# A change to a kernel

A Trainium2 kernel in raw Bass. Each change is traced through the code before it is run; then its result is given, and at the end why.

## The inputs

From the reference program:

~~~python
D_MODEL = 1024
BATCH = 1
SEQ = 1024
DEPTH = 1
N_MEM = 256
ML_HEADS = 4
ML_DIM = 1024
ML_HEAD_DIM = ML_DIM // ML_HEADS
ML_CHUNK = 128
HG_EXPAND = 128
HG_DIM = 1024
HG_HEADS = HG_DIM // HG_EXPAND
HG_VDIM = HG_DIM // HG_HEADS
HG_CHUNK = 64
X_HEADS = 4
X_HEAD_DIM = D_MODEL // X_HEADS
D_FF = 2816
CONV_W = 3
EPS = 1e-6
IN_SPLITS = (2 * ML_DIM, ML_DIM, ML_DIM, 4 * ML_HEADS,
             HG_DIM, HG_DIM, HG_DIM, HG_DIM, HG_DIM,
             D_MODEL, D_MODEL)
IN_DIM = 4 * ML_DIM + 4 * ML_HEADS + 5 * HG_DIM + 2 * D_MODEL
kernel_name = "hybrid_mlstm_hgrn2_gated_merge_encoder"
_drawn_inputs = setup_inputs
def setup_inputs(seed: int = 0) -> dict:
    key = jax.random.key(seed)
    ks = jax.random.split(key, 26)
    f32 = jnp.float32
    def nrm(k, shape, scale):
        return jax.random.normal(k, shape, f32) * scale
    def gain(k, shape):
        return 1.0 + 0.02 * jax.random.normal(k, shape, f32)
    fbias_mask = jnp.array([0.0, 1.0, 0.0, 1.0], f32)[:, None]
    ml_gate_b = (fbias_mask * jnp.linspace(3.0, 6.0, ML_HEADS, dtype=f32)[None, :])[None] \
        + nrm(ks[6], (DEPTH, 4, ML_HEADS), 0.1)
    return {
        "x": nrm(ks[0], (BATCH, SEQ, D_MODEL), 1.0),
        "mem": nrm(ks[1], (BATCH, N_MEM, D_MODEL), 1.0),
        "norm_mix_g": gain(ks[2], (DEPTH, D_MODEL)),
        "w_in": nrm(ks[3], (DEPTH, D_MODEL, IN_DIM), D_MODEL ** -0.5),
        "ml_conv_w": nrm(ks[4], (DEPTH, CONV_W, 2 * ML_DIM), CONV_W ** -0.5),
        "ml_conv_b": nrm(ks[5], (DEPTH, 2 * ML_DIM), 0.02),
        "ml_gate_b": ml_gate_b,
        "ml_norm_g": gain(ks[7], (DEPTH, ML_DIM)),
        "hg_lb": nrm(ks[8], (2, DEPTH + 1, HG_DIM), 0.1),
        "hg_norm_g": gain(ks[9], (DEPTH, HG_DIM)),
        "w_branch_m": nrm(ks[10], (DEPTH, ML_DIM, D_MODEL), ML_DIM ** -0.5),
        "w_branch_h": nrm(ks[11], (DEPTH, HG_DIM, D_MODEL), HG_DIM ** -0.5),
        "w_out": nrm(ks[12], (DEPTH, D_MODEL, D_MODEL), D_MODEL ** -0.5),
        "norm_x_g": gain(ks[13], (DEPTH, D_MODEL)),
        "norm_mem_g": gain(ks[14], (DEPTH, D_MODEL)),
        "w_q_x": nrm(ks[15], (DEPTH, D_MODEL, D_MODEL), D_MODEL ** -0.5),
        "w_kv_x": nrm(ks[16], (DEPTH, D_MODEL, 2 * D_MODEL), D_MODEL ** -0.5),
        "w_o_x": nrm(ks[17], (DEPTH, D_MODEL, D_MODEL), D_MODEL ** -0.5),
        "norm_ffn_g": gain(ks[18], (DEPTH, D_MODEL)),
        "w_up": nrm(ks[19], (DEPTH, D_MODEL, 2 * D_FF), D_MODEL ** -0.5),
        "ffn_conv_w": nrm(ks[20], (DEPTH, CONV_W, D_FF), CONV_W ** -0.5),
        "ffn_conv_b": nrm(ks[21], (DEPTH, D_FF), 0.02),
        "w_down": nrm(ks[22], (DEPTH, D_FF, D_MODEL), D_FF ** -0.5),
        "norm_final_g": gain(ks[23], (D_MODEL,)),
    }
def setup_inputs(seed=0):
    import zlib
    import numpy as np
    out = dict(_drawn_inputs(seed))
    spreads = {}
    factors = {'norm_mix_g': 3.933,
     'ml_conv_b': 64.0,
     'ml_norm_g': 21.671,
     'hg_lb': 8.0,
     'hg_norm_g': 8.0,
     'norm_x_g': 8.0,
     'norm_mem_g': 8.0,
     'norm_ffn_g': 14.424,
     'ffn_conv_b': 19.316,
     'norm_final_g': 8.441}
    for name, (base, spread) in spreads.items():
        noise = np.random.default_rng([zlib.crc32(name.encode()), seed]).standard_normal(out[name].shape)
        drawn = base * np.exp(spread * noise) if base else spread * noise
        out[name] = __import__('jax').numpy.asarray(drawn.astype(out[name].dtype))
    for name, factor in factors.items():
        out[name] = (out[name] * factor).astype(out[name].dtype)
    return out
~~~

## The kernel

This version passes the check below. Parts that the changes do not touch are left out, as marked.

~~~python
from contextlib import ExitStack
import concourse.bass as bass
from concourse import mybir
ALU = mybir.AluOpType
ACT = mybir.ActivationFunctionType
F32 = mybir.dt.float32
F32R = mybir.dt.float32r
U8 = mybir.dt.uint8
AX_X = mybir.AxisListType.X
P = 128
D = 1024
T = 1024
M = 256
KT = D // P
NT = T // P
HALF = T // 2
BC = 256
# ... lines 18 to 21 left out
LEVELS = 7
ROWS = 36
# ... lines 24 to 26 left out
class Blk:
    def __init__(self, base, i=0, step=0):
        self.base, self.i, self.step = base, i, step
        self.slot = base % 2
    def ahead(self, k):
        return Blk(self.base + k, self.i, self.step)
    def count(self, k=0):
        return self.i * self.step + (self.base + 1 + k) if self.step else self.base + 1 + k
    def slot_dmas(self):
        c = 16 * (self.base // 2 + 1)
        return self.i * (8 * self.step) + c if self.step else c
    def unit(self, u, k=0):
        c = FIRST_UNITS + 4 * (self.base - k - KV - 1) + u + 1
        return self.i * (4 * self.step) + c if self.step else c
KV = 8
# ... lines 42 to 68 left out
class Line:
    def __init__(self, eng, sem):
        self.eng, self.sem, self.n = eng, sem, 0
    def __call__(self, ins):
        self.n += 1
        ins.then_inc(self.sem, 1)
        self.eng.wait_ge(self.sem, self.n)
    def free(self, ins):
        self.n += 1
        ins.then_inc(self.sem, 1)
    def restart(self):
        self.eng.sem_clear(self.sem)
        self.n = 0
def signal(eng, ins, sem, value):
    ins.then_inc(sem, 1)
    eng.wait_ge(sem, value)
# ... lines 85 to 95 left out
def build(nc, A, out):
    x, mem = A["x"][0], A["mem"][0]
    w_in = A["w_in"][0].rearrange("(k p) n -> p k n", p=P)
    def wk(name):
        return A[name][0].rearrange("(k p) n -> p k n", p=P)
    with ExitStack() as ctx:
        def sb(name, shape, dt=F32, c=ctx):
            return c.enter_context(nc.sbuf_tensor(name, shape, dt))
        def sem(name):
            return ctx.enter_context(nc.semaphore(name))
# ... lines 106 to 115 left out
        mergedT = dram("merged_T", [D, T])
        x2_d = dram("x_after_mix", [T, D])
        x3_d = dram("x_after_attention", [T, D])
        attT_d = dram("attended_T", [D, T])
        kxT_d = dram("mem_keys_T", [D, M])
        vx_d = dram("mem_values", [M, D])
        ident = sb("ident", [P, P])
        lmask = sb("lmask", [P, LEVELS, P], U8)
        cmask = sb("cmask", [P, 2, P])
        ones = sb("ones", [P, P])
        sel8 = sb("sel8", [ROWS, 8])
# ... lines 127 to 130 left out
        colT = sb("colT", [P, 200])
        lb_raw = colT[:, 0:32].rearrange("p (d l h) -> p d l h", d=2, l=2)
        hg_g, ml_g, mcb = colT[:, 32:40], colT[:, 40:48], colT[:, 48:64]
        mcw = colT[:, 64:112].rearrange("p (w k) -> p w k", w=3)
        fcb = colT[:, 112:134]
        fcw = colT[:, 134:200].rearrange("p (w k) -> p w k", w=3)
# ... lines 137 to 146 left out
        per_hg = sb("per_hg", [P, 1])
        eps_col = sb("eps_col", [P, 1])
        gcol = sb("gcol", [P, 2])
        raw = sb("raw", [P, 2, KT * BC])
        whi = sb("whi", [P, 2, KT, BC], F32R)
        wlo = sb("wlo", [P, 2, KT, BC], F32R)
        ev = sb("ev", [P, 4, HALF])
        w4 = raw[:, :, :].rearrange("p s (k n) -> p s k n", k=KT)
        a_hi = sb("a_hi", [P, KT, T], F32R)
        with ExitStack() as c:
# ... lines 157 to 164 stand in the diff
            gf = sb("gf", [ROWS, T], F32, c)
            gm = sb("gm", [ROWS, T], F32, c)
            gbc = sb("gbc", [ROWS, T], F32, c)
            gw = sb("gw", [ROWS, 3, T], F32, c)
            greset = sb("greset", [ROWS, T], F32, c)
            gms = sb("gms", [ROWS, NT], F32, c)
            gre = sb("gre", [ROWS, NT], F32, c)
            prow = sb("prow", [P, 2, P], F32, c)
            gdec = sb("gdec", [ROWS, NT], F32, c)
            gds = sb("gds", [ROWS, NT, 8], F32, c)
            lmask_f = sb("lmask_f", [P, LEVELS, P], F32, c)
# ... lines 176 to 210 left out
        with ExitStack() as c:
            acc = sb("acc", [P, NT, D], F32, c)
            with ExitStack() as c1:
                kx = sb("kx", [P, 8, M], F32, c1)
                vx = sb("vx", [P, 2, D], F32, c1)
# ... lines 216 to 220 left out
                with ExitStack() as c2:
                    na = dict(xn=sb("xn_A", [P, XN, D], F32, c2), junk=sb("junk_A", [P, D], F32, c2), gb=sb("gb_A", [P, D], F32, c2))
            with ExitStack() as c1:
                ga = sb("ga", [P, 2, T], F32, c1)
                h_hi = sb("h_hi", [P, 2, T], F32R, c1)
                h_lo = sb("h_lo", [P, 2, T], F32R, c1)
                gfin = sb("gfin", [P, D], F32, c1)
        ps = ctx.enter_context(nc.psum_tensor("ps", [P, 8, 512], F32))
        psw = ps[:, :, :].rearrange("p b n -> p (b n)")
        const_ld, param_ld, g2_ld, ones_done, col_tr, col_ready, col_done, w_ld0 = [
# ... lines 231 to 238 stand in the diff
            sem(n) for n in ("dve_line", "pool_line", "h_qld", "h_vld", "h_sig", "h_init", "h_lv", "h_upd")]
        h_updy, h_yc, h_pred, h_diag, h_kdt, h_kd, h_u, h_s = [
            sem(n) for n in ("h_updy", "h_yc", "h_pred", "h_diag", "h_kdt", "h_kd", "h_u", "h_s")]
        h_o, h_ss, h_sq, h_rs, h_gate, h_silu, h_y, h_yt = [
            sem(n) for n in ("h_o", "h_ss", "h_sq", "h_rs", "h_gate", "h_silu", "h_y", "h_yt")]
        h_ytc, h_st, conv_rd, conv_sig, conv_st, m_kt, m_kn, m_sel = [
            sem(n) for n in ("h_ytc", "h_st", "conv_rd", "conv_sig", "conv_st", "m_kt", "m_kn", "m_sel")]
        m_sc, m_arg, m_exp, m_p, m_kw, m_qw, m_in, m_hm = [
            sem(n) for n in ("m_sc", "m_arg", "m_exp", "m_p", "m_kw", "m_qw", "m_in", "m_hm")]
        m_uf, m_ub, m_c, m_ss, m_rs, m_q_ld, m_k_ld, m_one = [
            sem(n) for n in ("m_uf", "m_ub", "m_c", "m_ss", "m_rs", "m_q_ld", "m_k_ld", "m_one")]
        m_e_ld = [sem("m_e_ld%d" % k) for k in range(2)]
        m_w_ld = [sem("m_w_ld%d" % k) for k in range(2)]
        m_og, m_y, m_yt, m_ytc, m_st, op_hi, op_lo, gt_ld0 = [
            sem(n) for n in ("m_og", "m_y", "m_yt", "m_ytc", "m_st", "op_hi", "op_lo", "gt_ld0")]
        gt_ld1, gt_sig, br_done, br_st0, br_st1, kx_ld, a_sc, a_mx = [
            sem(n) for n in ("gt_ld1", "gt_sig", "br_done", "br_st0", "br_st1", "kx_ld", "a_sc", "a_mx")]
        a_exp, a_nrm, a_tr, a_pt, a_att, a_ev, a_st, acc_ld = [
            sem(n) for n in ("a_exp", "a_nrm", "a_tr", "a_pt", "a_att", "a_ev", "a_st", "acc_ld")]
        f_conv, f_gelu, f_mul, f_hi, f_lo, f_dn, f_acc, fin_sq = [
            sem(n) for n in ("f_conv", "f_gelu", "f_mul", "f_hi", "f_lo", "f_dn", "f_acc", "fin_sq")]
        fin_rs, fin_mul, fin_st, h_sgate, h_q, h_keys, h_ksum = [
            sem(n) for n in ("fin_rs", "fin_mul", "fin_st", "h_sgate", "h_q", "h_keys", "h_ksum")]
        m_v_ld, m_o_ld = [
            sem(n) for n in ("m_v_ld", "m_o_ld")]
        a_ld = [sem("a_ld%d" % k) for k in range(KT)]
# ... lines 265 to 279 stand in the diff
                sp.dma_start(w4[:, b.slot], src).then_inc(w_ld[b.slot], 16)
            def stream(base, count, col):
                with sp.Fori(0, count // 2) as i:
                    for j in range(2):
# ... lines 284 to 301 stand in the diff
            with sp.Fori(0, 8) as i:
                for j, col in ((0, 0), (1, 2048)):
                    c = sp.snap(i * BC + col)
                    weights(Blk(B_ML + j, i, 2), w_in[:, :, at(c, BC)])
            stream(B_GATE, 8, MERGE_COL)
            wbh, wbm = wk("w_branch_h"), wk("w_branch_m")
            for j in range(4):
                weights(Blk(B_BRANCH + 2 * j), wbh[:, :, j * BC:(j + 1) * BC])
                weights(Blk(B_BRANCH + 2 * j + 1), wbm[:, :, j * BC:(j + 1) * BC])
            for b0, name in ((B_OUT, "w_out"), (B_Q, "w_q_x"), (B_O, "w_o_x")):
                for j in range(4):
                    weights(Blk(b0 + j), wk(name)[:, :, j * BC:(j + 1) * BC])
            wup = wk("w_up")
            raw_dn = raw[:, :, :].rearrange("p s (k n) -> p s k n", k=2)
            def up_weights(g, half):
                c = g.times(BC, half * FF)
                weights(g.up(half), wup[:, :, at(c if isinstance(c, int) else sp.snap(c), BC)])
            def down_weights(g, before):
                b, r = g.down(before), g.times(BC, -before * BC)
                sp.wait_ge(w_lo, b.count(-2))
                rows_ = A["w_down"][0][at(r if isinstance(r, int) else sp.snap(r), BC), :]
                sp.dma_start(raw_dn[:, b.slot], rows_.rearrange("(k p) n -> p k n", p=P)).then_inc(w_ld[b.slot], 16)
# ... lines 324 to 330 left out
            with sp.Fori(0, FF_TURNS) as i:
# ... lines 332 to 336 left out
        def _(pool):
            line = Line(pool, pool_line)
            line(pool.memset(ones[:], 1.0))
            line(pool.memset(per_ml[:], 1.0 / BC))
            line(pool.memset(per_hg[:], 1.0 / P))
            line(pool.memset(eps_col[:], EPS))
            signal(pool, pool.memset(negh[:], -0.5), ones_done, 1)
            def norm_rs(w):
                pool.wait_ge(n_sq, w + 1)
                if w >= NT:
                    pool.wait_ge(n_mul, w - NT + 1)
# ... lines 348 to 357 stand in the diff
                        A["ml_conv_w"][0].rearrange("w (k p) -> (w k) p", p=P), A["ffn_conv_b"].rearrange("a (k p) -> (a k) p", p=P),
                        A["ffn_conv_w"][0].rearrange("w (k p) -> (w k) p", p=P)):
                n = src.shape[0]
                pool.dma_start(prow[r % 112:r % 112 + n, r // 112], src).then_inc(param_ld, 16)
                r += n
            gbias = A["ml_gate_b"][0].rearrange("g h -> h g")
# ... lines 364 to 369 stand in the diff
            for d in range(2):
                pool.dma_start(gi[BWD * d:BWD * d + 4], gT[8 * d:8 * d + 4, :]).then_inc(grow_ld, 16)
                pool.dma_start(gf[BWD * d:BWD * d + 4], gT[8 * d + 4:8 * d + 8, :]).then_inc(grow_ld, 16)
            pool.wait_ge(grow_dve, 2)
            pool.dma_start(rowsD[0], gbc[:]).then_inc(rows_st, 16)
            pool.wait_ge(grow_act, 2)
            pool.dma_start(rowsD[1], gw[:, 0]).then_inc(rows_st, 16)
            pool.wait_ge(st[0], 16 * 13)
            pool.wait_ge(st[1], 16 * 12)
            pool.wait_ge(rows_st, 32)
            pool.wait_ge(grow_act, 4)
            pool.wait_ge(g_tr, 1)
            def load_q(h):
                for k in range(3):
                    r = h * P + k * D if isinstance(h, int) else pool.snap(h * P + k * D)
                    pool.dma_start(qfb[:, k], hT[at(r, P), :]).then_inc(h_qld, 16)
            def load_v(h):
                for k in range(2):
                    c = h * P + k * D if isinstance(h, int) else pool.snap(h * P + k * D)
                    pool.dma_start(vg[:, k], hN[:, at(c, P)].rearrange("(c p) n -> p c n", p=P)).then_inc(h_vld, 16)
            def hg_pool(h, last):
# ... lines 391 to 394 left out
                for c in range(2):
                    pool.wait_ge(conv_sig, h * 2 + c + 1)
                    line(pool.tensor_tensor(cv[:], cv[:], cs[:], ALU.mult))
# ... lines 398 to 400 left out
                signal(pool, pool.tensor_tensor(gv, gv, vg[:, 1], ALU.mult), h_silu, h + 1)
                pool.wait_ge(h_ss, h + 1)
                line(pool.tensor_tensor(rstd[:, 1], ss[:, 1], per_hg[:].to_broadcast([P, 8]), ALU.mult))
                line(pool.tensor_tensor(rstd[:, 1], rstd[:, 1], eps_col[:].to_broadcast([P, 8]), ALU.add))
                signal(pool, pool.tensor_tensor(rstd[:, 1], rstd[:, 1], negh[:].to_broadcast([P, 8]), ALU.pow), h_rs, h + 1)
# ... lines 406 to 409 left out
            pool.wait_ge(st[0], 16 * 21)
            pool.wait_ge(st[1], 16 * 20)
# ... lines 412 to 416 left out
            def ml_cols(j, k):
                return at(j * BC + k * D if isinstance(j, int) else pool.snap(j * BC + k * D), BC)
# ... lines 419 to 424 left out
            def load_rows(dst, kind, j, h, loaded):
                for d in range(2):
                    r = BWD * d + j if isinstance(j, int) else pool.snap(j + BWD * d)
                    o = HALF * (d ^ h)
                    pool.dma_start(dst[:, d, o:o + HALF], rowsD[kind, at(r, 1), o:o + HALF].to_broadcast([P, HALF])).then_inc(loaded, 16)
# ... lines 430 to 439 left out
            pool.wait_ge(st[0], 16 * 29)
            pool.wait_ge(st[1], 16 * 28)
            load_mv(0)
            def ml_pool(j, first, last=False):
# ... lines 444 to 446 left out
                for s in range(NT):
                    jump = NT - 1 - 2 * s
                    if s:
# ... lines 450 to 455 left out
                        pool.tensor_tensor(view(qw, s % 2 * 4 * P, [2 * P, 2], [P, 2], [1, P]),
                                           view(mq, s * P, [jump * P, 2], [T, 2], [1, P]),
                                           view(wrow, s * P, [T + jump * P, 2], [0, 2], [1, P]), ALU.mult).then_inc(m_qw, 1)
                    if s < NT - 1:
                        if s >= 2:
                            pool.wait_ge(m_ub, j * (NT - 1) + s - 1)
                        pool.tensor_tensor(kw[:, s % 2], view(kN, s * BC, [jump * BC, 2], [1, BC]),
                                           view(hcol, 2 * NT + 2 * s, [2 * jump + 1, 2], [0, BC]), ALU.mult).then_inc(m_kw, 1)
# ... lines 464 to 490 left out
            def operand_loads(dst, src, tiles, loaded):
                for k in tiles:
                    pool.dma_start(dst[:, k], src[k * P:(k + 1) * P, :]).then_inc(loaded[k], 16)
            def gate_loads(q):
                j, kind, c = q // 4, 1 - q // 2 % 2, q % 2
                r = kind * D + j * BC + c * P
# ... lines 497 to 499 left out
            operand_loads(a_raw, yT_d[D:2 * D, :], range(KT), a_ld)
            pool.wait_ge(m_st, 64)
            operand_loads(b_raw, yT_d[0:D, :], range(KT), b_ld)
            pool.wait_ge(st[0], 16 * 37)
            pool.wait_ge(st[1], 16 * 36)
# ... lines 505 to 513 left out
            for j in range(4):
                pool.dma_start(acc[:, :, j * BC:(j + 1) * BC], x[:, j * BC:(j + 1) * BC].rearrange("(t p) n -> p t n", p=P)) \
                    .then_inc(x_ld[j], 16)
            pool.wait_ge(br_done, 16)
            pool.dma_start(na["gb"][:], A["norm_x_g"].to_broadcast([P, D])).then_inc(g2_ld, 16)
            pool.dma_start(kx[:], kxT_d.rearrange("(k p) m -> p k m", p=P)).then_inc(kx_ld, 16)
            pool.dma_start(vx[:], vx_d.rearrange("(c p) n -> p c n", p=P)).then_inc(kx_ld, 16)
            for t in range(NT):
                norm_rs(10 + t)
# ... lines 523 to 527 left out
            pool.dma_start(na["gb"][:], A["norm_ffn_g"].to_broadcast([P, D])).then_inc(g2_ld, 16)
            for t in range(NT):
                norm_rs(18 + t)
            pool.wait_ge(n_lo, 26)
            pool.dma_start(gfin[:], A["norm_final_g"].rearrange("(a n) -> a n", a=1).to_broadcast([P, D])).then_inc(acc_ld, 16)
            for t in range(NT):
                pool.wait_ge(fin_sq, t + 1)
                line(pool.tensor_scalar(rstd[:, 1, t:t + 1], ss[:, 1, t:t + 1], 1.0 / D, EPS, ALU.mult, ALU.add))
                signal(pool, pool.tensor_tensor(rstd[:, 1, t:t + 1], rstd[:, 1, t:t + 1], negh[:], ALU.pow), fin_rs, t + 1)
        @block.scalar
        def _(act):
            line = Line(act, act_line)
            def split_hi(b, sem=None, value=None):
                act.wait_ge(w_ld[b.slot], b.slot_dmas())
                if sem is not None:
                    act.wait_ge(sem, value)
                elif b.step or b.base >= KV + 3:
                    act.wait_ge(unit_done, b.ahead(-2).unit(3))
                elif b.base >= 2:
                    act.wait_ge(unit_done, FIRST_UNITS if b.base == KV + 2 else b.base - 1)
                signal(act, act.activation(whi[:, b.slot], w4[:, b.slot], ACT.Copy), w_hi, b.count())
            def unit_out(b, u):
                act.wait_ge(unit_done, b.unit(u))
# ... lines 551 to 558 stand in the diff
                    src = acc[:, t]
                if w >= NT:
                    act.wait_ge(n_rs, w - NT + 1)
                signal(act, act.activation(bufs["junk"][:], src, ACT.Square,
                                           accum_out=ss[:, 0, w % NT:w % NT + 1]), n_sq, w + 1)
            def norm_hi(w, t, hi):
                act.wait_ge(n_tr, w + 1)
                b0 = (4 + 2 * (w % 2)) * 512
                signal(act, act.activation(hi[:, :, t * P:(t + 1) * P],
                                           psw[:, b0:b0 + D].rearrange("p (k t) -> p k t", k=KT), ACT.Copy), n_hi, w + 1)
            def kv_out(n):
                act.wait_ge(unit_done, n + 1)
                if n >= 2:
                    act.wait_ge(kv_st[n % 2], 16 * (n // 2))
                signal(act, act.activation(ev[:, n % 2], ps[:, n % 2], ACT.Copy), ev_done, n + 1)
                dst = kxT_d[n * BC:(n + 1) * BC, :] if n < 4 else vx_d[:, (n - 4) * BC:(n - 3) * BC]
# ... lines 575 to 595 stand in the diff
                signal(act, act.activation(ev[0:16, u], ps[0:16, u], ACT.Copy), ev_done, KV + 1 + u)
            act.dma_start(gT.rearrange("g (u n) -> g u n", u=2), ev[0:16, 0:2]).then_inc(st[0], 16)
            def raw_block(b, dst, stores):
                split_hi(b.ahead(1))
                for c in range(2):
                    if stores[c] is not None:
                        act.wait_ge(st[c], stores[c])
                    for u in (2 * c, 2 * c + 1):
                        unit_out(b, u)
                    dst(c)
            def put_t(t, row):
                def go(c):
                    r = row + c * P if isinstance(row, int) else row[c]
                    act.dma_start(t[at(r, P), :].rearrange("p (u n) -> p u n", u=2), ev[:, 2 * c:2 * c + 2]).then_inc(st[c], 16)
                return go
            def put_n(t, col):
                def go(c):
                    act.dma_start(t[c * 512:(c + 1) * 512, at(col, BC)].rearrange("(j p) n -> p j n", p=P),
                                  ev[:, 2 * c:2 * c + 2].rearrange("p u (j n) -> p (u j) n", n=BC)).then_inc(st[c], 16)
# ... lines 615 to 630 left out
            for b in range(2):
                ins = act.activation(qc[:, 12 * b:12 * b + 12],
                                     view(ps, (4 + b) * 512, [ROWS, 12], [BWD, 2], [1, 4]), ACT.Copy)
                line.free(ins)
            line(act.activation(decb[:].rearrange("p c d h -> p (c d h)"), ps[:, 6, 0:64], ACT.Copy))
# ... lines 636 to 649 left out
            def hg_act(h, step, last=False):
# ... lines 651 to 653 left out
                row = act.snap(h * P + D) if step else D
# ... lines 655 to 678 left out
                for l in range(1, LEVELS):
                    level_keys(l)
                    if l in (1, 3, 5):
                        u = l // 2
                        if u != 1:
                            act.wait_ge(st[u // 2], h * 16 + 16 * (21 - u // 2))
# ... lines 685 to 729 left out
            def ml_act(j, step, last=False):
# ... lines 731 to 734 left out
                def gate_unit(k):
                    blk, u = b[k // 4], k % 4
                    c = u // 2
                    if u % 2 == 0:
                        act.wait_ge(st[c], j * 32 + 16 * (29 - c + k // 4))
                    act.wait_ge(unit_done, blk.unit(u))
                    signal(act, act.activation(ev[:, u], ps[:, u % 2], ACT.Copy), ev_done, blk.unit(u))
                    if u % 2:
                        act.dma_start(mgT[at(rowg[k // 4][c], P), :].rearrange("p (u n) -> p u n", u=2),
                                      ev[:, 2 * c:2 * c + 2]).then_inc(st[c], 16)
# ... lines 745 to 800 left out
            for n in range(8):
# ... lines 802 to 808 left out
                for c in range(2):
                    act.wait_ge(gt_ld[q % 2], 16 * (q // 2 + 1))
                    signal(act, act.activation(gt[:, q % 2], gt[:, q % 2], ACT.Sigmoid), gt_sig, q + 1)
                    if n == 0:
                        act.wait_ge(st[c], 16 * (37 - c))
# ... lines 814 to 834 left out
            for j in range(X_HEADS):
# ... lines 836 to 864 left out
                else:
                    for d in range(2):
                        signal(act, act.activation(a_hi[:, KT - 2 + d], psw[:, 2048 + d * D:2048 + (d + 1) * D], ACT.Copy),
                               op_hi, 4 * KT - 1 + d)
            for n in range(4):
                split_hi(Blk(B_O + n + 1))
            norm_act(18)
            def split_down(g, before):
                split_hi(g.down(before), unit_done, g.unit(before == 0, 3))
            def split_up(g, half, offset=0):
                n = g.g + offset
                if half == 0:
                    split_hi(g.up(0, offset), unit_done, g.unit(n != 1, 3, offset - 1))
                elif n < 2:
                    split_hi(g.up(1, offset), unit_done, g.unit(1, 3, offset - 1))
                else:
                    split_hi(g.up(1, offset), f_dn, g.times(16, 16 * (offset - 1)))
            def ff_act(g, last=False):
                split_up(g, 1)
                for half in range(2):
                    if half and g.g:
                        split_down(g, 1)
                    for u in range(4):
# ... lines 888 to 894 left out
                        signal(act, act.activation(ev[:, u], ps[:, u], ACT.Copy), ev_done, g.unit(half, u))
# ... lines 896 to 905 left out
                signal(act, act.activation(h_hi[:], ga[:], ACT.Copy), f_hi, g.times(1, 1))
# ... lines 907 to 912 left out
            for t in range(NT):
                act.wait_ge(f_acc, 16 * (NFF - 1) + 2 * t + 2)
                signal(act, act.activation(ga[:, t % 2], acc[:, t], ACT.Square, accum_out=ss[:, 1, t:t + 1]), fin_sq, t + 1)
            for t in range(NT):
                act.wait_ge(fin_mul, t + 1)
                act.dma_start(out[0, t * P:(t + 1) * P, :], acc[:, t]).then_inc(fin_st, 16)
            act.wait_ge(fin_st, 16 * NT)
        @block.vector
        def _(dve):
            line = Line(dve, dve_line)
            def split_lo(b):
                dve.wait_ge(w_hi, b.count())
                signal(dve, dve.tensor_tensor(wlo[:, b.slot], w4[:, b.slot], whi[:, b.slot], ALU.subtract), w_lo, b.count())
# ... lines 926 to 956 stand in the diff
            signal(dve, dve.tensor_tensor(lb_raw[:, :, 1], lb_raw[:, :, 0], lb_raw[:, :, 1], ALU.subtract), col_done, 1)
            for k in range(4):
                split_lo(Blk(B_HGT + k + 1))
                if k == 0:
                    dve.wait_ge(grow_ld, 64)
                    for d in range(2):
                        r = slice(BWD * d, BWD * d + 4)
                        line.free(dve.tensor_scalar(gi[r], gi[r], gate_bias[r, 0:1], None, ALU.add))
                        line(dve.tensor_scalar(gf[r], gf[r], gate_bias[r, 1:2], None, ALU.add))
                    signal(dve, dve.scalar_tensor_tensor(gw[:, 0], gf[:], -1.0, gf[:], ALU.mult, ALU.min), grow_dve, 1)
                if k == 1:
                    dve.wait_ge(grow_act, 1)
                    line(dve.scalar_tensor_tensor(gf[:], gf[:], 0.0, gw[:, 1], ALU.min, ALU.subtract))
                    F_, B_ = slice(0, 4), slice(BWD, BWD + 4)
                    line.free(dve.tensor_tensor_scan(gm[F_], gf[F_], gi[F_], 0.0, ALU.add, ALU.max))
                    line.free(dve.tensor_tensor_scan(gm[B_, ::-1], gf[B_, ::-1], gi[B_, ::-1], 0.0, ALU.add, ALU.max))
                    line.free(dve.tensor_tensor_scan(gbc[F_], greset[F_], gf[F_], 0.0, ALU.mult, ALU.add))
                    line(dve.tensor_tensor_scan(gbc[B_, ::-1], greset[B_, ::-1], gf[B_, ::-1], 0.0, ALU.mult, ALU.add))
                    line(dve.tensor_tensor(gi[:], gi[:], gbc[:], ALU.subtract))
                    line(dve.tensor_tensor(gbc[:], gbc[:], gm[:], ALU.subtract))
                    line.free(dve.tensor_copy(gms[F_, 1:NT], gm[F_, P - 1:T - P:P]))
                    line.free(dve.tensor_copy(gms[B_, 0:NT - 1], gm[B_, P::P]))
                    line.free(dve.tensor_copy(gre[F_], gbc[F_, P - 1::P]))
                    line(dve.tensor_copy(gre[B_], gbc[B_, 0::P]))
                    c3 = lambda a: a.rearrange("p (c t) -> p c t", c=NT)
                    bc = lambda a: a[:].rearrange("p (c o) -> p c o", o=1).to_broadcast([ROWS, NT, P])
                    line.free(dve.tensor_tensor(c3(gw[:, 0]), c3(gbc[:]), bc(gms), ALU.add))
                    line.free(dve.tensor_tensor(c3(gw[:, 2]), c3(gi[:]), bc(gre), ALU.add))
                    line.free(dve.tensor_scalar(gw[:, 1], gm[:], -1.0, None, ALU.mult))
                    signal(dve, dve.tensor_tensor(gdec[:], gre[:], gms[:], ALU.add), grow_dve, 2)
                if k == 2:
                    dve.wait_ge(grow_act, 2)
                    signal(dve, dve.tensor_tensor(gds[:], gdec[:].rearrange("p (c o) -> p c o", o=1).to_broadcast([ROWS, NT, 8]),
                                                  sel8[:].rearrange("p (o h) -> p o h", o=1).to_broadcast([ROWS, NT, 8]), ALU.mult),
                           grow_dve, 3)
            with dve.Fori(2, 6) as i:
                for j in range(2):
                    split_lo(Blk(B_HGT + j + 1, i, 2))
            with dve.Fori(0, 3) as i:
                for j in range(2):
                    split_lo(Blk(B_HGN + j + 1, i, 2))
            def conv(x_, y_, w_, k):
                if k == 0:
                    return dve.tensor_scalar(y_[:, 0:T], x_[:, 0:T], w_[1], w_[3], ALU.mult, ALU.add)
                if k == 1:
                    return dve.scalar_tensor_tensor(y_[:, 1:T], x_[:, 0:T - 1], w_[0], y_[:, 1:T], ALU.mult, ALU.add)
                return dve.scalar_tensor_tensor(y_[:, 0:T - 1], x_[:, 1:T], w_[2], y_[:, 0:T - 1], ALU.mult, ALU.add)
            lvl = lambda l: (fkd, 0) if l == 0 else (tot, level_tot(l))
            def hg_start(h):
                line.free(dve.tensor_copy(lb_h[:, 0], lb[:, :, at(h, 1)].rearrange("p d o -> p (d o)")))
                line(dve.tensor_copy(lb_h[:, 1], lb_rest[:, :, at(h, 1)].rearrange("p d o -> p (d o)")))
                dve.wait_ge(h_sgate, h + 1)
                for d in range(2):
                    line(dve.tensor_scalar(fkd[:, d], qfb[:, 2 - d], lb_h[:, 1, 1 - d:2 - d], lb_h[:, 0, 1 - d:2 - d], ALU.mult, ALU.add))
                for d in range(2):
                    line(dve.tensor_scalar(Y[:, d], fkd[:, 1 - d], -1.0, 1.0, ALU.mult, ALU.add))
                for l in range(LEVELS):
                    (a, o), n = lvl(l), T >> l
                    ins = dve.tensor_tensor(view(tot, level_tot(l + 1), [1, n]), view(a, o, [2, n]), view(a, o + 1, [2, n]), ALU.mult)
# ... lines 1016 to 1021 left out
            def hg_dve(h, step, last=False):
# ... lines 1023 to 1035 left out
                def update(l):
# ... lines 1037 to 1043 left out
                    dve.tensor_tensor(view(X, 0, *dims), view(X, 0, *dims),
                                      view(a, o + 1, [nb_ - 1, 2], [2, nb_ // 2], [0, hh]), ALU.mult).then_inc(h_upd, 1)
# ... lines 1046 to 1055 left out
                for l in range(LEVELS):
                    update(l)
                    b0 = 2048 + ((l + 1) % 2) * D
                    dve.wait_ge(col_ready, 1)
# ... lines 1060 to 1223 left out
            def natural_add(b0, q0):
                for n in range(4):
# ... lines 1226 to 1228 left out
                    for u in range(4):
                        dve.wait_ge(unit_done, Blk(b0 + n).unit(u))
                        a = acc[:, 2 * u:2 * u + 2, n * BC:(n + 1) * BC]
                        dve.tensor_tensor(a, a, ps[:, u].rearrange("p (j n) -> p j n", n=BC), ALU.add).then_inc(res_add, 1)
# ... lines 1233 to 1309 left out
        def _(pe):
# ... lines 1311 to 1316 left out
            def half_T(b, u, part, op):
# ... lines 1318 to 1323 left out
                for k in ks:
                    for q, (sw, mw) in enumerate(((0, 0), (0, 1), (1, 0))):
                        ins = pe.matmul(ps[:, u], W[sw][:, b.slot, k, c * P:(c + 1) * P], op[mw][:, k, t * HALF:(t + 1) * HALF],
# ... lines 1327 to 1329 left out
            def first_T(b, op, o0):
                pe.wait_ge(w_lo, b.count())
                for k in range(KT):
                    pe.wait_ge(op_lo, o0 + k + 1)
                    for u in range(4):
# ... lines 1335 to 1337 left out
                        for q, (sw, mw) in enumerate(((0, 0), (0, 1), (1, 0))):
                            ins = pe.matmul(ps[:, u], W[sw][:, b.slot, k, c * P:(c + 1) * P], op[mw][:, k, t * HALF:(t + 1) * HALF],
# ... lines 1340 to 1342 left out
            def half_N(b, u, part, op, o0=None):
# ... lines 1344 to 1348 left out
                for k in range(KT):
                    if o0 is not None and u == part == 0:
                        pe.wait_ge(op_lo, o0 + k + 1)
                    for q, (sw, mw) in enumerate(((0, 0), (0, 1), (1, 0))):
                        ins = pe.matmul(ps[:, u, part * BC:(part + 1) * BC], op[sw][:, k, t * P:(t + 1) * P], W[mw][:, b.slot, k],
# ... lines 1354 to 1357 left out
                for u in range(4):
                    fn(b, u, 0, op)
                    fn(b, u, 1, op)
            opA, opB = (a_hi, a_lo), (b_hi, b_lo)
            def norm_tr(w, bufs):
                pe.wait_ge(n_mul, w + 1)
                if w >= 2:
                    pe.wait_ge(n_lo, w - 1)
                b0 = (4 + 2 * (w % 2)) * 512
                slot = w % 2 if w < 10 else (w - 10) % NT % XN
# ... lines 1368 to 1378 stand in the diff
                for c in range(2):
                    for k in range(KT):
                        for q, (sw, mw) in enumerate(((0, 0), (0, 1), (1, 0))):
                            if n < 4:
                                l_, r_ = W[sw][:, n % 2, k, c * P:(c + 1) * P], opA[mw][:, k, 0:M]
                            else:
# ... lines 1385 to 1402 stand in the diff
                        ins = pe.matmul(ps[:, u], W[sw][:, KV % 2, k, 0:P], opA[mw][:, k, u * HALF:(u + 1) * HALF],
                                        start=k == 0 and q == 0, stop=k == KT - 1 and q == 2)
                ins.then_inc(unit_done, 1)
            for k in range(4):
                if k == 3:
                    pe.wait_ge(grow_dve, 3)
                    for q in range(3):
                        for c in range(NT):
                            i = q * NT + c
                            o = (4 + i // 12) * 512 + (i % 12) * ROWS
                            src = gw[:, 1 + q] if q < 2 else gi
                            pe.transpose(psw[:, o:o + ROWS], src[:, c * P:(c + 1) * P], ident[0:ROWS, 0:ROWS])
                    pe.matmul(ps[:, 6, 0:64], ones[0:ROWS, :], gds[:].rearrange("p c h -> p (c h)"), start=True, stop=True).then_inc(g_tr, 1)
# ... lines 1416 to 1422 left out
            def hg_pe(h, step):
                bT, bN = Blk(B_ML, h, step), Blk(B_ML + 1, h, step)
                chunk = lambda t, c: t[:, c * P:(c + 1) * P]
                pair = lambda k, c: psw[:, 2048 + k * D + c * P:2048 + k * D + (c + 1) * P]
# ... lines 1427 to 1456 left out
                for d in range(2):
                    pe.wait_ge(h_pred, h * LEVELS + LEVELS - 1 + d)
                    for c in range(NT):
                        ins = pe.transpose(pair(d, c), Y[:, d, c * P:(c + 1) * P], ident[:])
# ... lines 1461 to 1673 left out
def _constants(np):
# ... lines 1675 to 1682 left out
    sel8 = np.zeros((ROWS, 8), np.float32)
    for j in range(ML_HEADS):
        onehot[j, j] = onehot[BWD + j, j] = 1.0
        sel8[j, j] = sel8[BWD + j, ML_HEADS + j] = 1.0
# ... lines 1687 to 1703 left out
~~~

## The check

Each version is built for the chip and then run in the instruction-level simulator with its race detector on. The run must end, and the outputs must be finite and agree with the reference within bounds. A version can fail by a data race, a semaphore race, a deadlock, NaN or inf, wrong values, a read of memory that it has not written, or a refusal by the build. The simulator fills memory that was never written with NaN and refuses most reads of bytes that still belong to an earlier tile.

## Change 1, to the kernel above

~~~diff
--- before.py
+++ after.py
@@ -157,8 +157,8 @@
             a_raw = sb("a_raw", [P, KT, T], F32, c)
         a_lo = sb("a_lo", [P, KT, T], F32R)
         def norm_bufs(tag, c):
-            return dict(xt=sb("xt" + tag, [P, 2, D], F32, c), xn=sb("xn" + tag, [P, 2, D], F32, c),
-                        junk=sb("junk" + tag, [P, D], F32, c), gb=sb("gb" + tag, [P, D], F32, c))
+            return dict(xt=sb("xt" + tag, [P, 4, D], F32, c), xn=sb("xn" + tag, [P, 2, D], F32, c),
+                        junk=sb("junk" + tag, [P, D], F32, c), gb=sb("gb" + tag, [P, 2, D], F32, c))
         with ExitStack() as c:
             nb = norm_bufs("_0", c)
             gi = sb("gi", [ROWS, T], F32, c)
@@ -231,8 +231,10 @@
             sem(n) for n in ("const_ld", "param_ld", "g2_ld", "ones_done", "col_tr", "col_ready", "col_done", "w_ld0")]
         w_ld1, w_hi, w_lo, unit_done, ev_done, st0, st1, kv_st0 = [
             sem(n) for n in ("w_ld1", "w_hi", "w_lo", "unit_done", "ev_done", "st0", "st1", "kv_st0")]
-        kv_st1, nld0, nld1, g_ld, n_sq, n_rs, n_mul, n_tr = [
-            sem(n) for n in ("kv_st1", "nld0", "nld1", "g_ld", "n_sq", "n_rs", "n_mul", "n_tr")]
+        kv_st1, id_ld, g_ld, n_sq, n_rs, n_mul, n_tr = [
+            sem(n) for n in ("kv_st1", "id_ld", "g_ld", "n_sq", "n_rs", "n_mul", "n_tr")]
+        nld = [sem("nld%d" % k) for k in range(4)]
+        g1_ld = sem("g1_ld")
         n_hi, n_lo, grow_ld, grow_dve, grow_act, g_tr, rows_st, act_line = [
             sem(n) for n in ("n_hi", "n_lo", "grow_ld", "grow_dve", "grow_act", "g_tr", "rows_st", "act_line")]
         dve_line, pool_line, h_qld, h_vld, h_sig, h_init, h_lv, h_upd = [
@@ -265,15 +267,12 @@
         b_ld = [sem("b_ld%d" % k) for k in range(KT)]
         x_ld = [sem("x_ld%d" % k) for k in range(4)]
         res_add = sem("res_add")
-        w_ld, st, kv_st, nld = (w_ld0, w_ld1), (st0, st1), (kv_st0, kv_st1), (nld0, nld1)
+        w_ld, st, kv_st = (w_ld0, w_ld1), (st0, st1), (kv_st0, kv_st1)
         gt_ld, br_st = (gt_ld0, gt_ld1), (br_st0, br_st1)
         block = ctx.enter_context(nc.Block())
         NORM0 = [("mem", t) for t in range(2)] + [("x", t) for t in (2, 3, 4, 5, 6, 7, 0, 1)]
         @block.sync
         def _(sp):
-            for t, name in ((ident, "c_ident"), (lmask_f, "c_lmask"), (cmask, "c_cmask"),
-                            (sel8, "c_sel8"), (greset, "c_reset")):
-                sp.dma_start(t[:], A[name]).then_inc(const_ld, 16)
             def weights(b, src):
                 if b.step or b.base >= 2:
                     sp.wait_ge(w_lo, b.count(-2))
@@ -284,18 +283,28 @@
                         c = sp.snap(i * (2 * BC) + (col + j * BC))
                         weights(Blk(base + j, i, 2), w_in[:, :, at(c, BC)])
             w_kv = wk("w_kv_x")
-            for w, (name, t) in enumerate(NORM0):
-                if w == 0:
-                    sp.dma_start(nb["gb"][:], A["norm_mem_g"].to_broadcast([P, D])).then_inc(g_ld, 16)
-                if w == 2:
-                    sp.wait_ge(n_mul, 2)
-                    sp.dma_start(nb["gb"][:], A["norm_mix_g"].to_broadcast([P, D])).then_inc(g_ld, 16)
-                if w >= 2:
-                    sp.wait_ge(n_mul, w - 1)
+            def rows_in(w):
+                name, t = NORM0[w]
+                if w >= 4:
+                    sp.wait_ge(n_mul, w - 3)
                 src = mem if name == "mem" else x
-                sp.dma_start(nb["xt"][:, w % 2], src[t * P:(t + 1) * P, :]).then_inc(nld[w % 2], 16)
-                if w >= 1 and w - 1 < KV:
-                    weights(Blk(w - 1), w_kv[:, :, (w - 1) * BC:w * BC])
+                sp.dma_start(nb["xt"][:, w % 4], src[t * P:(t + 1) * P, :]).then_inc(nld[w % 4], 16)
+            def kv_weights(n):
+                weights(Blk(n), w_kv[:, :, n * BC:(n + 1) * BC])
+            rows_in(0)
+            sp.dma_start(ident[:], A["c_ident"]).then_inc(id_ld, 16)
+            sp.dma_start(nb["gb"][:, 0], A["norm_mem_g"].to_broadcast([P, D])).then_inc(g_ld, 16)
+            kv_weights(0)
+            rows_in(1)
+            kv_weights(1)
+            rows_in(2)
+            sp.dma_start(nb["gb"][:, 1], A["norm_mix_g"].to_broadcast([P, D])).then_inc(g1_ld, 16)
+            rows_in(3)
+            for t, name in ((lmask_f, "c_lmask"), (cmask, "c_cmask"), (sel8, "c_sel8"), (greset, "c_reset")):
+                sp.dma_start(t[:], A[name]).then_inc(const_ld, 16)
+            for w in range(4, len(NORM0)):
+                rows_in(w)
+                kv_weights(w - 2)
             weights(Blk(KV), w_in[:, :, GATE_COL:GATE_COL + BC])
             stream(B_HGT, 12, HG_T_COL)
             stream(B_HGN, 8, HG_N_COL)
@@ -348,10 +357,6 @@
                 r = rstd[:, 0, w % NT:w % NT + 1]
                 line(pool.tensor_scalar(r, ss[:, 0, w % NT:w % NT + 1], 1.0 / D, EPS, ALU.mult, ALU.add))
                 signal(pool, pool.tensor_tensor(r, r, negh[:], ALU.pow), n_rs, w + 1)
-            norm_rs(0)
-            norm_rs(1)
-            for t in (gi, gf, gm, gbc, gms, gre):
-                line(pool.memset(t[:], 0.0))
             r = 0
             for src in (A["hg_lb"].rearrange("d l (h p) -> (d l h) p", p=P), A["hg_norm_g"].rearrange("a (k p) -> (a k) p", p=P),
                         A["ml_norm_g"].rearrange("a (k p) -> (a k) p", p=P), A["ml_conv_b"].rearrange("a (k p) -> (a k) p", p=P),
@@ -364,6 +369,10 @@
             for d in range(2):
                 pool.dma_start(gate_bias[BWD * d:BWD * d + 4, :], gbias[:, 2 * d:2 * d + 2],
                                allow_slow_non_contiguous=True).then_inc(param_ld, 16)
+            for w in range(2):
+                norm_rs(w)
+            for t in (gi, gf, gm, gbc, gms, gre):
+                line(pool.memset(t[:], 0.0))
             for w in range(2, len(NORM0)):
                 norm_rs(w)
             pool.wait_ge(st[0], 16)
@@ -551,8 +560,8 @@
                 signal(act, act.activation(ev[:, u], ps[:, u], ACT.Copy), ev_done, b.unit(u))
             def norm_sq(w, bufs):
                 if w < 10:
-                    act.wait_ge(nld[w % 2], 16 * (w // 2 + 1))
-                    src = bufs["xt"][:, w % 2]
+                    act.wait_ge(nld[w % 4], 16 * (w // 4 + 1))
+                    src = bufs["xt"][:, w % 4]
                 else:
                     t = (w - 10) % NT
                     act.wait_ge(res_add, 16 * ((w - 10) // NT) + 12 + t // 2 + 1)
@@ -575,21 +584,23 @@
                 act.dma_start(dst.rearrange("(c p) m -> p c m", p=P),
                               ev[:, n % 2].rearrange("p (c m) -> p c m", c=2)).then_inc(kv_st[n % 2], 16)
             norm_sq(0, nb)
-            for w, (name, t) in enumerate(NORM0):
+            norm_sq(1, nb)
+            norm_hi(0, 0, a_hi)
+            split_hi(Blk(0))
+            norm_sq(2, nb)
+            norm_hi(1, 1, a_hi)
+            split_hi(Blk(1))
+            act.wait_ge(col_tr, 1)
+            line.free(act.activation(colT[:, 0:112], ps[:, 3, 0:112], ACT.Copy))
+            signal(act, act.activation(colT[:, 112:200], ps[:, 3, P:P + 88], ACT.Copy), col_ready, 1)
+            for w in range(2, len(NORM0)):
                 if w + 1 < len(NORM0):
                     norm_sq(w + 1, nb)
-                if w == 2:
-                    act.wait_ge(col_tr, 1)
-                    line.free(act.activation(colT[:, 0:112], ps[:, 0, 0:112], ACT.Copy))
-                    signal(act, act.activation(colT[:, 112:200], ps[:, 0, P:P + 88], ACT.Copy), col_ready, 1)
-                    split_hi(Blk(0))
-                    split_hi(Blk(1))
-                if w >= 2:
-                    kv_out(w - 2)
-                    split_hi(Blk(w))
+                kv_out(w - 2)
+                split_hi(Blk(w))
                 if w == 8:
                     act.wait_ge(unit_done, KV)
-                norm_hi(w, t, a_hi)
+                norm_hi(w, NORM0[w][1], a_hi)
             for u in range(2):
                 act.wait_ge(unit_done, KV + 1 + u)
                 act.wait_ge(kv_st[u], 64)
@@ -926,31 +937,34 @@
             def norm_mul(w, bufs):
                 dve.wait_ge(n_rs, w + 1)
                 if w in (0, 2):
-                    dve.wait_ge(g_ld, 16 if w == 0 else 32)
+                    dve.wait_ge(g1_ld if w else g_ld, 16)
+                gb = bufs["gb"][:, w // 2 > 0] if w < 10 else bufs["gb"][:]
                 if w in (10, 18):
                     dve.wait_ge(g2_ld, 16 if w == 10 else 32)
-                src = bufs["xt"][:, w % 2] if w < 10 else acc[:, (w - 10) % NT]
+                src = bufs["xt"][:, w % 4] if w < 10 else acc[:, (w - 10) % NT]
                 slot, first = (w % 2, 0) if w < 10 else ((w - 10) % NT % XN, 10 + (w - 10) // NT * NT)
                 if w >= first + (2 if w < 10 else XN):
                     dve.wait_ge(n_tr, w - (2 if w < 10 else XN) + 1)
                 signal(dve, dve.scalar_tensor_tensor(bufs["xn"][:, slot], src, rstd[:, 0, w % NT:w % NT + 1],
-                                                     bufs["gb"][:], ALU.mult, ALU.mult), n_mul, w + 1)
+                                                     gb, ALU.mult, ALU.mult), n_mul, w + 1)
             def norm_lo(w, t, hi, lo):
                 dve.wait_ge(n_hi, w + 1)
                 b0 = (4 + 2 * (w % 2)) * 512
                 signal(dve, dve.tensor_tensor(lo[:, :, t * P:(t + 1) * P], psw[:, b0:b0 + D].rearrange("p (k t) -> p k t", k=KT),
                                               hi[:, :, t * P:(t + 1) * P], ALU.subtract), n_lo, w + 1)
             norm_mul(0, nb)
-            for w, (name, t) in enumerate(NORM0):
+            norm_mul(1, nb)
+            norm_lo(0, 0, a_hi, a_lo)
+            split_lo(Blk(0))
+            norm_mul(2, nb)
+            norm_lo(1, 1, a_hi, a_lo)
+            split_lo(Blk(1))
+            for w in range(2, len(NORM0)):
                 if w + 1 < len(NORM0):
                     norm_mul(w + 1, nb)
-                if w == 2:
-                    split_lo(Blk(0))
-                    split_lo(Blk(1))
-                if w >= 2:
-                    split_lo(Blk(w))
-                norm_lo(w, t, a_hi, a_lo)
-            dve.wait_ge(const_ld, 80)
+                split_lo(Blk(w))
+                norm_lo(w, NORM0[w][1], a_hi, a_lo)
+            dve.wait_ge(const_ld, 64)
             dve.wait_ge(param_ld, 144)
             line(dve.tensor_copy(lmask[:], lmask_f[:]))
             dve.wait_ge(col_ready, 1)
@@ -1368,11 +1382,10 @@
                 for k in range(KT):
                     ins = pe.transpose(psw[:, b0 + k * P:b0 + (k + 1) * P], bufs["xn"][:, slot, k * P:(k + 1) * P], ident[:])
                 ins.then_inc(n_tr, 1)
-            pe.wait_ge(const_ld, 80)
+            pe.wait_ge(id_ld, 16)
             def kv(n):
                 if n == 0:
                     pe.wait_ge(n_lo, 2)
-                    pe.wait_ge(col_ready, 1)
                 pe.wait_ge(w_lo, n + 1)
                 if n >= 2:
                     pe.wait_ge(ev_done, n - 1)
@@ -1385,18 +1398,19 @@
                                 l_, r_ = opA[sw][:, k, c * P:(c + 1) * P], W[mw][:, n % 2, k]
                             ins = pe.matmul(ps[:, n % 2, c * BC:(c + 1) * BC], l_, r_, start=k == 0 and q == 0, stop=k == KT - 1 and q == 2)
                 ins.then_inc(unit_done, 1)
-            for w in range(len(NORM0)):
+            norm_tr(0, nb)
+            norm_tr(1, nb)
+            pe.wait_ge(param_ld, 144)
+            pe.wait_ge(ones_done, 1)
+            pe.transpose(ps[:, 3, 0:112], prow[0:112, 0], ident[0:112, 0:112])
+            pe.transpose(ps[:, 3, P:P + 88], prow[0:88, 1], ident[0:88, 0:88]).then_inc(col_tr, 1)
+            for w in range(2, len(NORM0)):
+                kv(w - 2)
                 norm_tr(w, nb)
-                if w == 1:
-                    pe.wait_ge(param_ld, 144)
-                    pe.wait_ge(ones_done, 1)
-                    pe.transpose(ps[:, 0, 0:112], prow[0:112, 0], ident[0:112, 0:112])
-                    pe.transpose(ps[:, 0, P:P + 88], prow[0:88, 1], ident[0:88, 0:88]).then_inc(col_tr, 1)
-                if w >= 2:
-                    kv(w - 2)
             pe.wait_ge(n_lo, len(NORM0))
             pe.wait_ge(w_lo, KV + 1)
             pe.wait_ge(ev_done, KV)
+            pe.wait_ge(col_ready, 1)
             for u in range(2):
                 for k in range(KT):
                     for q, (sw, mw) in enumerate(((0, 0), (0, 1), (1, 0))):
~~~

### Trace

1. Hunks in order.
 - `norm_bufs`: `xt` 2 to 4 slots, `gb` `[P, D]` to `[P, 2, D]`; `xn` stays at 2.
 - Semaphores: `nld0`/`nld1` replaced by four `nld`; `id_ld` and `g1_ld` added.
 - SP: `ident` on `id_ld`, the other four constants on `const_ld`, `rows_in`/`kv_weights` in a new order, and the wait `n_mul, 2` before the second gain removed.
 - Pool: parameter DMAs moved ahead of `norm_rs(0)`, `norm_rs(1)` and the memsets.
 - ACT: `norm_sq` indexes by `w % 4`; peeled prologue; column copy reads bank 3.
 - DVE: gain chosen by slot, peeled prologue, `const_ld` wait 64.
 - PE: waits `id_ld`; column transposes go to bank 3; `kv(w - 2)` runs before `norm_tr(w)`; the `col_ready` wait moves after the loop.

2. Space. Growth is 8192 + 4096 = 12288 bytes. Printed persistent tensors: ident 512, lmask 896, cmask 1024, ones 512, sel8 32, colT 800, raw/whi/wlo 49152, ev 8192, a_hi 32768, a_lo 32768, about 126656. `a_raw` belongs to the scope closed before `a_lo`. First phase: norm buffers 36864, gi/gf/gm/gbc 16384, gw 12288, greset 4096, lmask_f 3584, prow 1024, the rest about 350, together near 74600. The sum is near 201250, against the about 208 KiB that the Trainium skill's SBUF page gives as usable. The omitted declarations would need over 11 KiB; the visible missing names (`ss`, `rstd`, `qc`, `decb`, gate bias) are small. An exact total cannot be formed.

3. Names and semaphore count. The list unpacks seven names from seven strings. The net addition is four semaphores, giving about 150 against the 256 on the core, of which some are reserved. No printed use of `nld0` or `nld1` remains.

4. Can an `xt` slot be overwritten early? `rows_in(4)` waits `n_mul >= 1`, and `norm_mul(0)` is the last reader of slot 0, behind `norm_sq(0)` through `n_sq` and `n_rs`. `rows_in(9)` waits `n_mul >= 6`, the reader of w=5, slot 1. ACT waits `16 * (w // 4 + 1)`: w=0 16, w=4 32, w=9 48 on `nld[1]` (w=1, 5, 9). A slot's next DMA is issued only after its previous count was consumed, so one DMA at a time counts there. The DMA page's warning about shared in-flight semaphores does not bite.

5. Gains. Slot 0 loads on `g_ld`, slot 1 on `g1_ld`, each with a full wait of 16, at w=0 and w=2. `w // 2 > 0` is False for w=0,1 and True for w=2..9, hence indices 0 and 1. The index is a Python bool, an int subclass; whether the builder treats it otherwise is not shown. The lost `n_mul, 2` wait protected a shared buffer that is now two slots. The later `na` dictionary has its own `[P, D]` `gb`, used with `[:]` for w >= 10.

6. Constants. Four DMAs give 64, and DVE waits 64 before `lmask_f`, `greset` and `sel8`. PE waits `id_ld` 16 before its first transpose. Does PE lose its order after `sel8` or `cmask`? The printed `gds` matmul waits `grow_dve, 3`, which follows DVE's wait. `cmask` readers lie in omitted lines, and no other `const_ld` wait is printed.

7. Prologue, looking for a cycle. ACT: sq0, sq1, hi0, split_hi0, sq2, hi1, split_hi1, column copy. DVE: mul0, mul1, lo0, split_lo0, mul2, lo1, split_lo1. PE: tr0, tr1, column transposes, kv0, tr2. SP issues rows 0..3 and weights 0,1 with no blocking wait. hi0 needs tr0, which needs mul0; mul2 needs `n_rs` 3 from sq2, and `n_tr` 1; lo1 needs hi1. The column transposes need `param_ld` 144 = 9 DMAs (seven row groups plus two biases), issued by Pool before it waits on anything outside itself, and `ones_done`. kv0 needs `n_lo` 2 and `w_lo` 1. All are reachable.

8. Middle trip, w=5. ACT sq6 needs `rows_in(6)`, which waits `n_mul` 3 behind `kv_weights(3)` waiting `w_lo` 2. kv_out(3) needs PE kv3: `w_lo` 4 (split_lo(3), the earlier trip) and `ev_done` 2. split_hi(5) needs weights(5), issued after `rows_in(7)` (`n_mul` 4) and `w_lo` 4. PE tr5 needs `n_mul` 6 from DVE's w=4 trip and `n_lo` 4. DVE mul6 needs `n_tr` 5. Nothing points forward.

9. Last trips. ACT at w=8 waits `unit_done` 8, meaning kv7, now PE's first work at w=9. Before it PE runs tr8, needing `n_mul` 9 (DVE at w=7) and `n_lo` 7. kv7 needs `w_lo` 8, split_lo(7), and `ev_done` 6. None depends on hi8, so the wait is met. hi8 writes tile 0 of `a_hi` only after kv7, and lo8 follows hi8, so the memory operands survive. split_hi(9) needs `unit_done` 8 and weights(9), whose wait is `w_lo` 8.

10. PSUM. kv uses banks 0 and 1; norm transposes use 4,5 and 6,7; the columns now use bank 3. Could ACT's copy meet PE in bank 3? PE waits `col_ready` before the gate matmuls, and the first four-bank units come after that. tr2 writes banks 4,5 after `n_lo` 1; lo0 followed hi0. kv(n) writes its bank after `ev_done >= n - 1`, which is kv_out(n-2). Every bank handover has a wait.

11. Operand reuse. split_hi(2) overwrites `whi` slot 0 after `unit_done` 1; kv0 itself followed `w_lo` 1, so split_lo(0) has read it. `xn` slot 0 is rewritten by mul2 after `n_tr` 1. For w=8, `ss`/`rstd` slot 0: sq8 waits `n_rs` 1, and the Pool write waits `n_mul` 1.

12. Pool. `prow` and bias DMAs touch buffers with no printed earlier writer. The memsets of `gi`, `gf` and the rest still precede the row loads behind `st[0]`. Rows 0..111 and 0..87 of `prow` are filled (32+8+8+16+48 and 22+66).

13. Addresses after `nb` move by 12 KiB, so later tensors overlay different early ones. Pool's next loads wait `rows_st` 32, `grow_act` 4 and `g_tr` 1, closing the late readers of `gbc`, `gw`, `gi` and `gds`. First writes by other engines in that phase are partly left out.

14. Forecast: no fault is found. The riskiest new access is hi8 overwriting the memory tile under the reordered PE loop, closed by `act.wait_ge(unit_done, KV)`. Residual doubt rests on the bool index, the unseen declarations and the shifted overlays.

Verdict before the run: it passes the check (chance of passing: 86 in 100).

### Result

The version passed the check. It also gave the right result on a Trainium2 chip.

## Why change 1 passed

A near version failed with a semaphore race:

~~~text
SemaphoreRace: DVE (I-3386) waits for semaphore $118 g_ld >= 16, which can be met by SP (I-54) (incremented it to 16) and also by SP (I-59) (incremented it to 32): on hardware the wait may pass after either.
~~~

From that version to this one:

~~~diff
--- before.py
+++ after.py
@@ -235,4 +235,5 @@
             sem(n) for n in ("kv_st1", "id_ld", "g_ld", "n_sq", "n_rs", "n_mul", "n_tr")]
         nld = [sem("nld%d" % k) for k in range(4)]
+        g1_ld = sem("g1_ld")
         n_hi, n_lo, grow_ld, grow_dve, grow_act, g_tr, rows_st, act_line = [
             sem(n) for n in ("n_hi", "n_lo", "grow_ld", "grow_dve", "grow_act", "g_tr", "rows_st", "act_line")]
@@ -298,5 +299,5 @@
             kv_weights(1)
             rows_in(2)
-            sp.dma_start(nb["gb"][:, 1], A["norm_mix_g"].to_broadcast([P, D])).then_inc(g_ld, 16)
+            sp.dma_start(nb["gb"][:, 1], A["norm_mix_g"].to_broadcast([P, D])).then_inc(g1_ld, 16)
             rows_in(3)
             for t, name in ((lmask_f, "c_lmask"), (cmask, "c_cmask"), (sel8, "c_sel8"), (greset, "c_reset")):
@@ -937,5 +938,5 @@
                 dve.wait_ge(n_rs, w + 1)
                 if w in (0, 2):
-                    dve.wait_ge(g_ld, 16 if w == 0 else 32)
+                    dve.wait_ge(g1_ld if w else g_ld, 16)
                 gb = bufs["gb"][:, w // 2 > 0] if w < 10 else bufs["gb"][:]
                 if w in (10, 18):
~~~

The easiest break was the gain loads. Before the change, `sp.wait_ge(n_mul, 2)` stood ahead of the `norm_mix_g` DMA. `n_mul` 2 follows DVE's wait for 16, so the second increment of `g_ld` could not reach that wait. The change gives `gb` two slots and drops this wait, so SP issues both gain DMAs with nothing from DVE between them. The second slot protects the bytes, not the count.

The near version kept both DMAs on `g_ld`, with waits of 16 and 32. Its message names that pair: DVE I-3386 waits for `g_ld >= 16`, which SP I-54 (to 16) or SP I-59 (to 32) can meet. This version sends the second load to `g1_ld` and waits with `dve.wait_ge(g1_ld if w else g_ld, 16)`, so each semaphore has one DMA and one full count.

The rule is in the message, and the Trainium skill's "DMA: Bandwidth & Descriptors" agrees: two DMAs in flight on one semaphore can fill a wait before the first has landed. The `xt` loads keep the rule by four `nld` semaphores and `sp.wait_ge(n_mul, w - 3)`.

The trace in hindsight. The forecast was right. Step 5 decided it: `g_ld` and `g1_ld` "each with a full wait of 16". It credits the lost `n_mul, 2` wait only with protecting a shared buffer and omits its second role, keeping the second load's increment away from the first wait. Step 4 applied the shared-semaphore warning to `xt` alone, and step 14 ranked hi8 riskiest, though step 9 closes it through `unit_done` 8.

Recounted and holding: 201248 bytes, 150 semaphores, 144 for nine parameter DMAs, 48 for w=9. The result settles the bool index and the fit in space. Step 13 rested on left-out lines; the pass found no fault in the shifted overlays.

To carry over. When a change double-buffers a load and removes the wait between two DMAs, check whether that wait also kept their increments of one semaphore apart; if so, and if nothing else orders the later increment after the earlier load's wait or after the increments which that wait counts, each load in flight that has a wait of its own needs its own semaphore. Loads covered by one wait for their full total, as `const_ld` at 64 and `param_ld` at 144, may share one.
